# A change to a kernel

A Trainium2 kernel in Tile for eight cores. Each change is traced through the code before it is run; then its result is given, and at the end why.

## The inputs

From the reference program:

~~~python
D_MODEL = 1024
BATCH = 1
SEQ = 2048
DEPTH = 2
DEC_BATCH = 1
DEC_SEQ = 512
PAST_LEN = 128
MIX_WIDTH = D_MODEL
POOL_WIDTH = MIX_WIDTH // 2
ATTN_WIDTH = MIX_WIDTH - POOL_WIDTH
POOL_WINDOWS = (2, 4, 8, 16)
N_POOL_GROUPS = len(POOL_WINDOWS)
POOL_GROUP_DIM = POOL_WIDTH // N_POOL_GROUPS
DIFF_HEAD_DIM = 64
N_HEADS = ATTN_WIDTH // (2 * DIFF_HEAD_DIM)
V_HEAD_DIM = 2 * DIFF_HEAD_DIM
ROPE_THETA = 10000.0
Q_BLOCK = 128
NORM_EPS = 1e-6
SUBLN_EPS = 1e-5
IN_WIDTH = 2 * POOL_WIDTH + 4 * ATTN_WIDTH
SPLIT_POINTS = (POOL_WIDTH, 2 * POOL_WIDTH, 2 * POOL_WIDTH + ATTN_WIDTH,
                2 * POOL_WIDTH + 2 * ATTN_WIDTH, 2 * POOL_WIDTH + 3 * ATTN_WIDTH)
kernel_name = "hybrid_pool_diffattn_encoder"
_drawn_inputs = setup_float32
def setup_float32(seed: int = 0) -> dict:
    key = jax.random.key(0)
    ks = jax.random.split(key, 14)
    f32 = jnp.float32
    return {
        "x_prompt": jax.random.normal(ks[0], (BATCH, SEQ, D_MODEL), f32),
        "x_sample": jax.random.normal(ks[1], (DEC_BATCH, DEC_SEQ, D_MODEL), f32),
        "pre_norm_g": 1.0 + 0.02 * jax.random.normal(ks[2], (DEPTH, D_MODEL), f32),
        "w_in": jax.random.normal(ks[3], (DEPTH, D_MODEL, IN_WIDTH), f32) * D_MODEL ** -0.5,
        "pool_w": jax.random.normal(ks[4], (DEPTH, N_POOL_GROUPS, POOL_GROUP_DIM, POOL_GROUP_DIM), f32) * POOL_GROUP_DIM ** -0.5,
        "pool_scale": 1.0 + 0.02 * jax.random.normal(ks[5], (DEPTH, POOL_WIDTH), f32),
        "lambda_q1": 0.1 * jax.random.normal(ks[6], (DEPTH, DIFF_HEAD_DIM), f32),
        "lambda_k1": 0.1 * jax.random.normal(ks[7], (DEPTH, DIFF_HEAD_DIM), f32),
        "lambda_q2": 0.1 * jax.random.normal(ks[8], (DEPTH, DIFF_HEAD_DIM), f32),
        "lambda_k2": 0.1 * jax.random.normal(ks[9], (DEPTH, DIFF_HEAD_DIM), f32),
        "subln_g": 1.0 + 0.02 * jax.random.normal(ks[10], (DEPTH, V_HEAD_DIM), f32),
        "w_out": jax.random.normal(ks[11], (DEPTH, MIX_WIDTH, D_MODEL), f32) * MIX_WIDTH ** -0.5,
        "post_norm_g": 1.0 + 0.02 * jax.random.normal(ks[12], (DEPTH, D_MODEL), f32),
    }
def setup_float32(seed=0):
    import zlib
    import numpy as np
    out = dict(_drawn_inputs(seed))
    spreads = {}
    factors = {'pool_scale': 3.444, 'lambda_q2': 2.851, 'subln_g': 3.72, 'post_norm_g': 2.752}
    for name, (base, spread) in spreads.items():
        noise = np.random.default_rng([zlib.crc32(name.encode()), seed]).standard_normal(out[name].shape)
        drawn = base * np.exp(spread * noise) if base else spread * noise
        out[name] = __import__('jax').numpy.asarray(drawn.astype(out[name].dtype))
    for name, factor in factors.items():
        out[name] = (out[name] * factor).astype(out[name].dtype)
    return out
def setup_inputs():
    return {k: jnp.asarray(v).astype(jnp.bfloat16) for k, v in setup_float32(0).items()}
~~~

## The kernel

This version passes the check below.

~~~python
import math
from collections import deque
import ml_dtypes
import numpy as np
import concourse.bass as bass
from concourse import mybir
F32 = mybir.dt.float32
BF16 = mybir.dt.bfloat16
I32 = mybir.dt.int32
ACT = mybir.ActivationFunctionType
ALU = mybir.AluOpType
AX = mybir.AxisListType
D = 1024
DEPTH = 2
H = 4
TP = 256
TS = 64
TOK = TP + TS
VW = 516
GROUPS = [list(range(8))]
ROWS = {0: 128, 1: 128, 2: 64}
ZLO, ZHI = 1e-26, 1e26
LN_EPS = 1e-6
def input_shard_spec():
    ranks = ("core_a", "core_b", "hbm")
    return {"x_prompt": (None, ranks, None), "x_sample": (None, ranks, None)}
def _tables():
    inv = (10000.0 ** (-np.arange(0, 64, 2, dtype=np.float32) / np.float32(64))).astype(np.float32)
    dims = np.arange(128) % 32
    cs = np.zeros((8, 128, 2, TOK), np.float32)
    cnt = np.zeros((8, 4, TOK), np.float32)
    for r in range(8):
        pos = np.concatenate([r * TP + np.arange(TP), r * TS + np.arange(TS)]).astype(np.float32)
        ang = inv[dims][:, None] * pos[None, :]
        cs[r, :, 0] = np.cos(ang)
        cs[r, :, 1] = np.sin(ang)
        for g in range(4):
            w = 2 << g
            for lo_, n, s, t0 in ((0, TP, 2048, r * TP), (TP, TS, 512, r * TS)):
                t = t0 + np.arange(n)
                lo = np.clip(t - w // 2, 0, s)
                hi = np.clip(t - w // 2 + w, 0, s)
                cnt[r, g, lo_:lo_ + n] = 1.0 / (hi - lo)
    rot = np.zeros((128, 128), np.float32)
    for m in range(128):
        if m % 64 < 32:
            rot[m + 32, m] = -1.0
        else:
            rot[m - 32, m] = 1.0
    blk = np.zeros((128, 2), np.float32)
    blk[:64, 0] = 1.0
    blk[64:, 1] = 1.0
    consts = np.concatenate([rot, np.eye(128, dtype=np.float32), blk], axis=1)
    return cs, cnt, consts
class _Kernel:
    CH = {"A": (128, 320), "B": (0, 128)}
    def __init__(self, tc, ins, outs):
        self.tc, self.nc, self.ins, self.outs = tc, tc.nc, ins, outs
        cs, cnt, cm = _tables()
        self.cs_d = self.nc.inline_tensor(cs)
        self.cnt_d = self.nc.inline_tensor(cnt.astype(ml_dtypes.bfloat16))
        self.cm_d = self.nc.inline_tensor(cm.astype(ml_dtypes.bfloat16))
    def load_consts(self):
        nc, ins, pool = self.nc, self.ins, self.const
        self.x = pool.tile([128, 3, D], BF16, name="x")
        nc.sync.dma_start(out=self.x[:, 1, :], in_=ins["x_prompt"][0, 128:256, :])
        nc.sync.dma_start(out=self.x[0:64, 2, :], in_=ins["x_sample"][0, :, :])
        nc.sync.dma_start(out=self.x[:, 0, :], in_=ins["x_prompt"][0, 0:128, :])
        cb = pool.tile([128, 258], BF16, name="cb")
        nc.scalar.dma_start(out=cb[:], in_=self.cm_d[:, :])
        self.rot, self.ident = cb[:, 0:128], cb[:, 128:256]
        rows = pool.tile([32, 128], BF16, name="rows")
        nc.vector.memset(rows[:], 0.0)
        nc.scalar.dma_start(out=rows[0:16, :], in_=ins["pre_norm_g"].rearrange("l (a b) -> (l a) b", b=128))
        nc.scalar.dma_start(out=rows[16:24, :], in_=ins["pool_scale"].rearrange("l (a b) -> (l a) b", b=128))
        nc.scalar.dma_start(out=rows[24:26, :], in_=ins["subln_g"][:, :])
        self.w = {}
        self.load_w(0, ("k",))
        self.gpid = nc.gpsimd.partition_id()
        self.cs = pool.tile([128, 2, TOK], F32, name="cs")
        nc.gpsimd.dma_start(out=self.cs[:], in_=self.cs_d[bass.ds(self.gpid, 1), :, :, :].rearrange("o p a t -> p (o a) t"))
        self.load_w(0, ("v", "q", "u"))
        pg = self.ps_pj.tile([128, 32], BF16, name="pg", tag="pj")
        nc.tensor.transpose(pg[:], rows[:], self.ident[0:32, 0:32])
        self.gv = pool.tile([128, 32], F32, name="gv")
        nc.vector.tensor_copy(self.gv[:], pg[:])
        self.vl = pool.tile([128, 3, VW], BF16, name="vl")
        nc.gpsimd.memset(self.vl[:], 1.0)
        self.qz = pool.tile([128, H, 2, TOK], BF16, name="qz")
        nc.gpsimd.memset(self.qz[:], 0.0)
        self.ea = pool.tile([128, 10, 128], BF16, name="ea")
        nc.gpsimd.memset(self.ea[:], 0.0)
        self.nhalf = pool.tile([128, 1], F32, name="nhalf")
        nc.vector.memset(self.nhalf[:], -0.5)
        self.rz = pool.tile([128, DEPTH, 3, H, 2], F32, name="rz")
        nc.gpsimd.memset(self.rz[:], 1.0)
    def late_consts(self):
        nc, ins, pool = self.nc, self.ins, self.const
        lam4 = self.work.tile([128, 4, DEPTH * 64], BF16, name="lam4", tag="tt")
        for i, n in enumerate(("lambda_q1", "lambda_k1", "lambda_q2", "lambda_k2")):
            nc.sync.dma_start(out=lam4[:, i, :], in_=ins[n][:, :].rearrange("l d -> (l d)").partition_broadcast(128))
        self.cnt = pool.tile([128, 4, TOK], BF16, name="cnt")
        nc.gpsimd.dma_start(out=self.cnt[:], in_=self.cnt_d[bass.ds(self.gpid, 1), :, :].rearrange("o g t -> (o g t)").partition_broadcast(128))
        self.pw = pool.tile([128, DEPTH, 4, 128], BF16, name="pw")
        nc.sync.dma_start(out=self.pw[:], in_=ins["pool_w"].rearrange("l g c d -> c l g d"))
        self.load_postg(0)
        self.subg = pool.tile([128, DEPTH], F32, name="subg")
        prod = self.work.tile([128, 2, DEPTH, 64], F32, name="lprod", tag="tt")
        nc.vector.tensor_tensor(prod[:, 0], lam4[:, 0, :].rearrange("p (l d) -> p l d", l=DEPTH), lam4[:, 1, :].rearrange("p (l d) -> p l d", l=DEPTH), op=ALU.mult)
        nc.vector.tensor_tensor(prod[:, 1], lam4[:, 2, :].rearrange("p (l d) -> p l d", l=DEPTH), lam4[:, 3, :].rearrange("p (l d) -> p l d", l=DEPTH), op=ALU.mult)
        ls = pool.tile([128, 2, DEPTH], F32, name="ls")
        nc.vector.reduce_sum(ls[:], prod[:], axis=AX.X)
        le = pool.tile([128, 2, DEPTH], F32, name="le")
        nc.scalar.activation(le[:], ls[:], ACT.Exp)
        self.nlam = pool.tile([128, DEPTH], F32, name="nlam")
        nc.vector.tensor_tensor(self.nlam[:], le[:, 1], le[:, 0], op=ALU.subtract)
        for l in range(DEPTH):
            li = 0.8 - 0.6 * math.exp(-0.3 * l)
            nc.vector.tensor_scalar(self.nlam[:, l:l + 1], self.nlam[:, l:l + 1], -li, None, op0=ALU.add)
            nc.vector.tensor_scalar(self.subg[:, l:l + 1], self.gv[:, 24 + l:25 + l], 0.5 * (1.0 - li), None, op0=ALU.mult)
        self.pscale = pool.tile([128, DEPTH * 4], F32, name="pscale")
        nc.vector.tensor_scalar(self.pscale[:], self.gv[:, 16:24], 0.5, None, op0=ALU.mult)
    def load_postg(self, l):
        self.postg = self.const.tile([128, D], BF16, name="postg", tag="postg")
        self.nc.sync.dma_start(out=self.postg[:], in_=self.ins["post_norm_g"][l, :].partition_broadcast(128))
    def load_w(self, l, names, after=None):
        nc, ins = self.nc, self.ins
        cols = {"u": 0, "zp": 512, "q": 1024, "k": 1536, "v": 2048, "za": 2560}
        for n in names:
            t = self.wpool.tile([128, 8, 512], BF16, name="w_" + n, tag="w", bufs=6)
            if n in ("o0", "o1"):
                c = 512 * int(n[1])
                src = ins["w_out"][l, :, c:c + 512]
            else:
                src = ins["w_in"][l, :, cols[n]:cols[n] + 512]
            d = nc.sync.dma_start(out=t[:], in_=src.rearrange("(k p) n -> p k n", p=128))
            if after is not None:
                self.tc.add_manual_dep(d.ins, after.ins.name, mybir.DependencyInfo(mybir.DependencyClass.Sync, mybir.DependencyReason.DATA), reason="exchange first")
            self.w[n] = t
    def fill(self, us):
        if self.hold > 0:
            self.hold -= us + 0.55
            return
        self.debt += us
        while self.debt > 0 and self.fq:
            c = self.step(self.fq, True)
            self.debt = self.debt - c if c >= 0 else 0
    def step(self, q, stream=False):
        try:
            c = next(q[0])
        except StopIteration:
            q.popleft()
            return 0.0
        if c >= 0:
            return c
        if stream:
            self.hold = -c
            return -1.0
        w = -c
        while w > 0 and self.fq2:
            w -= max(0.0, self.step(self.fq2))
        return 0.0
    def drain(self):
        self.hold = self.debt = 0
        while self.fq:
            self.step(self.fq)
    def drain2(self):
        while self.fq2:
            self.step(self.fq2)
    def run(self, *gens):
        for g in gens:
            self.fq.append(g)
        self.drain()
    def rstd(self, out, mean, shift):
        self.nc.vector.tensor_scalar(out, mean, shift, None, op0=ALU.add)
        self.nc.gpsimd.tensor_tensor(out, out, self.nhalf[0:out.shape[0], :], op=ALU.pow)
    def stats(self, t, n, rs, me):
        nc = self.nc
        m = ROWS[t]
        s = slice(512 * n, 512 * n + 512)
        junk = self.work.tile([128, 512], BF16, name="junk", tag="junk")
        ms = self.small.tile([128, 1], F32, name="ms")
        nc.scalar.activation(junk[0:m], self.x[0:m, t, s], ACT.Square, scale=1.0 / 32.0, accum_out=ms[0:m])
        if n == 0:
            nc.vector.tensor_scalar(me[0:m], ms[0:m], LN_EPS, None, op0=ALU.add)
        else:
            self.rstd(rs[0:m], ms[0:m], me[0:m])
    def prenorm(self, l, t):
        nc = self.nc
        m = ROWS[t]
        if l == 0:
            rs = self.small.tile([128, 1], F32, name="rs")
            me = self.small.tile([128, 1], F32, name="me")
            self.stats(t, 0, rs, me)
            self.stats(t, 1, rs, me)
            self.prs[t] = rs
        h = self.work.tile([128, D], BF16, name="h", tag="h")
        nc.vector.tensor_scalar(h[0:m], self.x[0:m, t, :], self.prs[t][0:m], None, op0=ALU.mult)
        yield -0.6
        pt = self.ps_pj.tile([128, 8, 128], BF16, name="pt", tag="pj")
        for k in range(8):
            nc.tensor.transpose(pt[:, k, 0:m], h[0:m, k * 128:(k + 1) * 128], self.ident[0:m, 0:m])
        a, b = t * 128, t * 128 + m
        g = self.gv[:, 8 * l:8 * l + 8]
        nc.vector.tensor_tensor(self.hT[:, 0:5, a:b], pt[:, 0:5, 0:m], g[:, 0:5].unsqueeze(2).to_broadcast([128, 5, m]), op=ALU.mult)
        for k in range(5, 8):
            nc.scalar.mul(self.hT[:, k, a:b], pt[:, k, 0:m], g[:, k:k + 1])
        if t == 2:
            nc.vector.tensor_copy(self.hT[:, :, 320:384], self.hT[:, :, 256:320])
        yield -0.8
    def proj(self, n, j, a, b):
        ps = self.ps_pj.tile([128, TOK], F32, name="p" + n, tag="pj")[:, 0:b - a]
        for k in range(8):
            self.nc.tensor.matmul(ps, self.w[n][:, k, j * 128:(j + 1) * 128], self.hT[:, k, a:b], start=(k == 0), stop=(k == 7))
            if k % 2 and k < 7:
                yield (b - a) / 975.0
        return ps
    def rope1(self, n, j, a, b):
        nc = self.nc
        w = b - a
        ps = yield from self.proj(n, j, a, b)
        kb = self.work.tile([128, TOK], BF16, name="kb", bufs=3)[:, 0:w]
        nc.scalar.copy(kb, ps)
        t1 = self.work.tile([128, TOK], F32, name="t1", tag="f320", bufs=4)[:, 0:w]
        nc.vector.tensor_tensor(t1, ps, self.cs[:, 0, a:b], op=ALU.mult)
        return kb, t1
    def rope2(self, kb, t1, a, b, dsts):
        nc = self.nc
        w = b - a
        pr = self.ps_pj.tile([128, TOK], F32, name="pr", tag="pj")[:, 0:w]
        nc.tensor.matmul(pr, self.rot, kb, start=True, stop=True)
        t2 = self.work.tile([128, TOK], F32, name="t2", tag="f320", bufs=4)[:, 0:w]
        nc.vector.tensor_tensor(t2, pr, self.cs[:, 1, a:b], op=ALU.mult)
        r = None
        for p, lo, hi, d in dsts:
            r = nc.vector.tensor_tensor(d, t1[p, lo - a:hi - a], t2[p, lo - a:hi - a], op=ALU.add)
        return r
    def roped(self, n, a, b, dsts):
        prev = None
        for h in range(H):
            cur = yield from self.rope1(n, h, a, b)
            yield (b - a) / 975.0
            if prev is not None:
                self.rope2(*prev, a, b, dsts(h - 1))
                yield (b - a) / 1950.0
            prev = cur
        r = self.rope2(*prev, a, b, dsts(H - 1))
        yield (b - a) / 1950.0
        return r
    def gather(self, every, mine, stream):
        with self.tc.collective(replica_groups=GROUPS, shared_outs=[every], sems=1, stream=stream + self.sfx) as cc:
            (recv,) = cc.sems
            cc.remote_dma_broadcast_einops(every, mine, remote_sem=recv, repeat="R p f -> S p R f")
            cc.wait_inc(recv, 16, acquire=[every])
    def layer_tiles(self):
        self.hT = self.lay.tile([128, 8, 384], BF16, name="hT")
        self.u = self.lay.tile([128, 4, TOK + 32], BF16, name="u")
        self.ed = self.lay.tile([128, 128], BF16, name="ed")
    def span(self, chunks):
        return min(self.CH[c][0] for c in chunks), max(self.CH[c][1] for c in chunks)
    def k_part(self, chunks):
        a, b = self.span(chunks)
        kl = {c: self.lay.tile([128, H, self.CH[c][1] - self.CH[c][0]], BF16, name="kl" + c) for c in chunks}
        yield from self.roped("k", a, b, lambda h: [(slice(0, 128), *self.CH[c], kl[c][:, h, :]) for c in chunks])
        self.kl = kl
        self.k_gather(chunks[0])
    def k_gather(self, c):
        w = self.CH[c][1] - self.CH[c][0]
        self.kt[c] = self.big.tile([128, 8, H, w], BF16, name="kt" + c, bufs=2 if c == "A" else 1)
        self.gather(self.kt[c][:].rearrange("p r h t -> p r (h t)"), self.kl[c][:].rearrange("p h t -> p (h t)"), "k" + c)
    def v_part(self, c):
        nc = self.nc
        for t in ((1, 2) if c == "A" else (0,)):
            ps = self.ps_pj.tile([128, 512], F32, name="pv", tag="pj")
            for k in range(8):
                nc.tensor.matmul(ps[:], self.hT[:, k, t * 128:(t + 1) * 128], self.w["v"][:, k, :], start=(k == 0), stop=(k == 7))
                if k % 2 and k < 7:
                    yield 0.52
            self.v_last = nc.vector.tensor_copy(self.vl[:, t, :].rearrange("p (h e) -> p h e", h=H)[:, :, 0:128], ps[:].rearrange("p (h e) -> p h e", h=H))
            yield 0.52
        n = 2 if c == "A" else 1
        self.va[c] = self.big.tile([128, 8, n * VW], BF16, name="va" + c, bufs=n)
        self.gather(self.va[c][:], self.vl[:, 1:3, :].rearrange("p t f -> p (t f)") if c == "A" else self.vl[:, 0, :], "v" + c)
    def fix_sample(self):
        self.kts = self.lay.tile([128, H, 8, TS], BF16, name="kts")
        self.nc.vector.tensor_copy(self.kts[:].rearrange("p h r t -> p r h t"), self.kt["A"][:, :, :, 128:192])
        va = self.va["A"]
        self.nc.vector.tensor_copy(va[64:128, 0:8:2, VW:], va[64:128, 1:8:2, VW:])
    def q_part(self, chunks):
        a, b = self.span(chunks)
        yield from self.roped("q", a, b, lambda h: [(slice(64 * c, 64 * c + 64), a, b, self.qz[64 * c:64 * c + 64, h, c, a:b]) for c in range(2)])
    def u_part(self, chunks):
        nc = self.nc
        a, b = self.span(chunks)
        for g in range(4):
            ps = yield from self.proj("u", g, a, b)
            hi = min(b, TP)
            nc.scalar.copy(self.u[:, g, 8 + a:8 + hi], ps[:, 0:hi - a])
            if b > TP:
                nc.scalar.copy(self.u[:, g, 24 + TP:24 + TP + TS], ps[:, TP - a:b - a])
            yield (b - a) / 975.0
    def edges(self):
        ed = self.ed[:].rearrange("p (g s e) -> p g s e", g=4, s=4)
        for i, o in enumerate((8, TP, 24 + TP, 16 + TP + TS)):
            self.nc.vector.tensor_copy(ed[:, :, i, :], self.u[:, :, o:o + 8])
        self.gather(self.ea[:, 1:9, :], self.ed[:], "e")
    def halos(self):
        eng, ea = self.nc.gpsimd, self.ea
        eg = lambda d, i: ea[:, bass.ds(self.gpid + d, 1), :].rearrange("p o (g s e) -> p (o g) s e", g=4, s=4)[:, :, i, :]
        eng.tensor_copy(self.u[:, :, 0:8], eg(0, 1))
        eng.tensor_copy(self.u[:, :, 8 + TP:16 + TP], eg(2, 0))
        eng.tensor_copy(self.u[:, :, 16 + TP:24 + TP], eg(0, 3))
        eng.tensor_copy(self.u[:, :, 24 + TOK:32 + TOK], eg(2, 2))
    def pool(self, l):
        nc, u = self.nc, self.u
        self.halos()
        yield 0.0
        n = TOK + 32
        df = self.work.tile([128, 4, TOK], BF16, name="df", bufs=1)
        cur, off, step = u, 0, 1
        for g in range(4):
            nxt = self.work.tile([128, 4 - g, n], BF16, name="s%d" % g, tag="s%d" % (g % 2), bufs=1)
            n -= step
            nc.vector.tensor_tensor(nxt[:, :, 0:n], cur[:, off:, 0:n], cur[:, off:, step:step + n], op=ALU.add)
            w = 2 << g
            for a, b, k in ((0, TP, 8), (TP, TOK, 24)):
                o = a + k - w // 2
                nc.vector.tensor_tensor(df[:, g, a:b], nxt[:, 0, o:o + b - a], self.cnt[:, g, a:b], op=ALU.mult)
            cur, off, step = nxt, 1, step * 2
            yield 0.0
        for a, b, k in ((0, TP, 8), (TP, TOK, 24)):
            nc.vector.tensor_tensor(df[:, :, a:b], df[:, :, a:b], u[:, :, a + k:b + k], op=ALU.subtract)
        yield -1.0
        for g in range(4):
            ps = self.ps_pj.tile([128, TOK], F32, name="po", tag="pj")
            nc.tensor.matmul(ps[:], self.pw[:, l, g, :], df[:, g, :], start=True, stop=True)
            nc.vector.scalar_tensor_tensor(self.mix[:, g, :], ps[:], self.pscale[:, 4 * l + g:4 * l + g + 1], self.szp[:, g, :], op0=ALU.mult, op1=ALU.mult)
            yield 0.16
    def silu(self, n):
        nc = self.nc
        out = self.lay.tile([128, 4, TOK], BF16, name="s" + n)
        setattr(self, "s" + n, out)
        for j in range(4):
            ps = yield from self.proj(n, j, 0, TOK)
            th = self.work.tile([128, TOK], F32, name="th", tag="f320", bufs=4)
            nc.scalar.activation(th[:], ps, ACT.Tanh, scale=0.5)
            nc.vector.scalar_tensor_tensor(out[:, j, :], th[:], 1.0, ps, op0=ALU.add, op1=ALU.mult)
            yield TOK / 975.0
    def finish_head(self, l, h, t, av):
        nc = self.nc
        m = ROWS[t]
        r = self.rz[0:m, l, t, h, :]
        nc.vector.reciprocal(r, av[0:m, :, 128])
        o1 = self.work.tile([128, 128], F32, name="o1")
        nc.vector.tensor_scalar(o1[0:m], av[0:m, 1, 0:128], r[:, 1:2], self.nlam[0:m, l:l + 1], op0=ALU.mult, op1=ALU.mult)
        o = self.work.tile([128, 128], F32, name="o", bufs=3)
        nc.vector.scalar_tensor_tensor(o[0:m], av[0:m, 0, 0:128], r[:, 0:1], o1[0:m], op0=ALU.mult, op1=ALU.add)
        ms = self.small.tile([128, 1], F32, name="ms2")
        jk = self.work.tile([128, 128], BF16, name="jk")
        nc.vector.tensor_tensor_reduce(jk[0:m], o[0:m], o[0:m], 1.0 / 128.0, 0.0, op0=ALU.mult, op1=ALU.add, accum_out=ms[0:m])
        rs = self.small.tile([128, 1], F32, name="rs2")
        self.rstd(rs[0:m], ms[0:m], 1e-5)
        def tail():
            on = self.work.tile([128, 128], BF16, name="on", bufs=12)
            nc.vector.tensor_scalar(on[0:m], o[0:m], rs[0:m], None, op0=ALU.mult)
            self.on[h, t] = on
        self.later.append([2, tail])
    def tick(self, all=False):
        for e in list(self.later):
            e[0] -= 1
            if all or e[0] <= 0:
                e[1]()
                self.later.remove(e)
    def mixin(self, l, t):
        nc = self.nc
        m = ROWS[t]
        self.tick(True)
        pt = self.ps_pj.tile([128, 4, 128], BF16, name="pm", tag="pj")
        for h in range(H):
            nc.tensor.transpose(pt[:, h, 0:m], self.on[h, t][0:m, :], self.ident[0:m, 0:m])
        s = slice(t * 128, t * 128 + m)
        nc.vector.scalar_tensor_tensor(self.mix[:, 4:8, s], pt[:, :, 0:m], self.subg[:, l:l + 1], self.sza[:, :, s], op0=ALU.mult, op1=ALU.mult)
        yield -0.6
    def units(self, ts):
        for t in ts:
            for h in range(H):
                if t == 2:
                    yield t, h, 0, True
                else:
                    for i in range(8):
                        yield t, h, i, i == 7
    def scores(self, u):
        nc = self.nc
        t, h, i, _ = u
        sc = self.ps_sc.tile([128, 512], F32, name="sc", tag="sc")
        if t == 2:
            for j in range(4):
                nc.tensor.matmul(sc[:, j * 128:(j + 1) * 128], self.kts[:, h, 2 * j:2 * j + 2, :].rearrange("p r t -> p (r t)"), self.qz[:, h, :, TP:TOK], start=True, stop=True)
        else:
            for e in range(2):
                k = self.kt["AB"[i // 4]][:, 2 * (i % 4) + e, h, 0:128]
                nc.tensor.matmul(sc[:, e * 256:(e + 1) * 256], k, self.qz[:, h, :, t * 128:(t + 1) * 128], start=True, stop=True)
        pt = self.work.tile([128, 512], BF16, name="pT", bufs=4)
        nc.scalar.activation(pt[:], sc[:], ACT.Exp, scale=0.125)
        return pt
    def values(self, u, pt):
        nc = self.nc
        t, h, i, last = u
        if t == 2:
            av = self.ps_av.tile([128, 2, 129], F32, name="av", tag="av")
            for j in range(4):
                for c in range(2):
                    nc.tensor.matmul(av[0:64, c, :], pt[:, j * 128 + c * 64:j * 128 + c * 64 + 64], self.va["A"][:, 2 * j, VW + h * 129:VW + h * 129 + 129], start=(j == 0 and c == 0), stop=(j == 3), skip_group_check=True)
            return av
        if i == 0:
            self.av = self.ps_av.tile([128, 2, 129], F32, name="av", tag="av")
        for e in range(2):
            va = self.va["AB"[i // 4]][:, 2 * (i % 4) + e, h * 129:h * 129 + 129]
            for c in range(2):
                nc.tensor.matmul(self.av[:, c, :], pt[:, e * 256 + c * 128:e * 256 + c * 128 + 128], va, start=(i == 0 and e == 0 and c == 0), stop=(i == 7 and e == 1), skip_group_check=True)
        return self.av
    def stream(self, l, ts, pace, hooks):
        us = list(self.units(ts))
        pts = [self.scores(us[0]), self.scores(us[1])]
        for n, u in enumerate(us):
            if n + 2 < len(us):
                pts.append(self.scores(us[n + 2]))
            self.fill(pace[u[0]])
            av = self.values(u, pts[n])
            self.tick()
            if u[3]:
                self.finish_head(l, u[1], u[0], av)
                if u[1] == H - 1 and u[0] in hooks:
                    hooks[u[0]]()
    def outproj(self, l, t):
        nc, x = self.nc, self.x
        m = ROWS[t]
        me = self.small.tile([128, 1], F32, name="me")
        rs = self.small.tile([128, 1], F32, name="rs")
        ys = []
        for n in range(2):
            y = self.ps_pj.tile([128, 512], F32, name="y", tag="pj")
            for k in range(8):
                nc.tensor.matmul(y[0:m], self.mix[:, k, t * 128:t * 128 + m], self.w["o%d" % n][:, k, :], start=(k == 0), stop=(k == 7))
                if k % 2 and k < 7:
                    yield 0.52
            junk = self.work.tile([128, 512], BF16, name="junk", tag="junk")
            ms = self.small.tile([128, 1], F32, name="ms")
            nc.scalar.activation(junk[0:m], y[0:m], ACT.Square, scale=1.0 / 32.0, accum_out=ms[0:m])
            if n == 0:
                nc.vector.tensor_scalar(me[0:m], ms[0:m], LN_EPS, None, op0=ALU.add)
            else:
                self.rstd(rs[0:m], ms[0:m], me[0:m])
            ys.append(y)
            yield 0.52
        yield -1.3
        last = l + 1 == DEPTH
        if not last:
            prs = self.small.tile([128, 1], F32, name="prs", bufs=6)
            pme = self.small.tile([128, 1], F32, name="pme")
            self.prs[t] = prs
        for n in range(2):
            s = slice(512 * n, 512 * n + 512)
            tt = self.work.tile([128, 512], F32, name="tt")
            nc.vector.scalar_tensor_tensor(tt[0:m], ys[n][0:m], rs[0:m], self.postg[0:m, s], op0=ALU.mult, op1=ALU.mult)
            nc.vector.tensor_tensor(x[0:m, t, s], tt[0:m], x[0:m, t, s], op=ALU.add)
            if last:
                self.final(t, n)
            else:
                self.stats(t, n, prs, pme)
        yield -2.5
    def final(self, t, n):
        m = ROWS[t]
        s = slice(512 * n, 512 * n + 512)
        fin = self.wpool.tile([128, 8, 512], BF16, name="fin", tag="w", bufs=6)
        self.gather(fin[0:m], self.x[0:m, t, s], "f%d" % n)
        if t < 2:
            dst = self.outs[0][0, :, s].rearrange("(r t p) d -> p t r d", r=8, t=2)[:, t]
        else:
            dst = self.outs[1][0, :, s].rearrange("(r p) d -> p r d", r=8)
        self.nc.sync.dma_start(out=dst, in_=fin[0:m])
    def body(self):
        tc = self.tc
        self.sfx = ""
        self.fq, self.fq2, self.later, self.hold, self.debt = deque(), deque(), [], 0, 0
        self.kt, self.va, self.on, self.prs = {}, {}, {}, {}
        eng = mybir.EngineType
        with tc.sbuf_pool(name="const", bufs=1) as self.const, tc.sbuf_pool(name="wts", bufs=1) as self.wpool, \
                tc.sbuf_pool(name="lay", bufs=1) as self.lay, tc.sbuf_pool(name="big", bufs=1) as self.big, \
                tc.sbuf_pool(name="work", bufs=2) as self.work, tc.sbuf_pool(name="small", bufs=4) as self.small, \
                tc.psum_pool(name="pj", bufs=3) as self.ps_pj, tc.psum_pool(name="sc", bufs=3) as self.ps_sc, \
                tc.psum_pool(name="av", bufs=2) as self.ps_av, tc.manual_schedule(engines={eng.PE, eng.Activation, eng.DVE}):
            self.load_consts()
            self.layer_tiles()
            self.run(self.prenorm(0, 1), self.prenorm(0, 2), self.prenorm(0, 0))
            self.run(self.k_part("AB"), self.v_part("A"))
            self.k_gather("B")
            self.run(self.v_part("B"), self.q_part("AB"), self.u_part("AB"))
            self.load_w(0, ("zp", "za"), after=self.v_last)
            self.late_consts()
            self.edges()
            for l in range(DEPTH):
                last = l + 1 == DEPTH
                self.mix = self.lay.tile([128, 8, TOK], BF16, name="mix")
                self.load_w(l, ("o0", "o1"))
                self.fix_sample()
                self.fq.extend((self.silu("zp"), self.silu("za"), self.pool(l)))
                def after1(l=l, last=last):
                    for t in (2, 1):
                        self.fq.append(self.mixin(l, t))
                        self.fq.append(self.outproj(l, t))
                    if not last:
                        self.fq.append(self.next_a(l + 1))
                self.stream(l, (2, 1, 0), {2: 0.35, 1: 0.35, 0: 0.5}, {1: after1})
                if last:
                    self.run(self.mixin(l, 0), self.outproj(l, 0))
                else:
                    self.drain()
                    self.fq2.extend((self.q_part("A"), self.u_part("A")))
                    self.run(self.mixin(l, 0), self.outproj(l, 0))
                    self.load_w(l + 1, ("zp", "za"))
                    self.load_postg(l + 1)
                    self.run(self.prenorm(l + 1, 0), self.k_part("B"), self.v_part("B"))
                    self.drain2()
                    self.run(self.q_part("B"), self.u_part("B"))
                    self.edges()
    def next_a(self, l):
        self.load_w(l, ("k", "v", "q", "u"))
        self.layer_tiles()
        yield from self.prenorm(l, 2)
        yield from self.prenorm(l, 1)
        yield from self.k_part("A")
        yield from self.v_part("A")
def kernel(tc, ins, outs):
    _Kernel(tc, ins, outs).body()
~~~

## The check

Each version is built for the chip and then run in the instruction-level simulator with its race detector on. The run must end, and the outputs must be finite and agree with the reference within bounds. A version can fail by a data race, a semaphore race, a deadlock, NaN or inf, wrong values, a read of memory that it has not written, or a refusal by the build. The simulator fills memory that was never written with NaN and refuses most reads of bytes that still belong to an earlier tile. Tile gives a tile its slot at its first write; tiles of one tag take their slots in the order in which the code first writes them, while other ready work may be reordered; a deadlock over slots is found when the kernel is built. The race detector takes semaphore waits and drains, with what follows from them, as order. Queue order serves between TensorE's matmuls and transposes, except in the row-tile case below; on another engine it does not order a compute instruction's write after an earlier compute instruction's read, whatever the distance. It also counts as data races, when nothing orders them, two engines on one PSUM bank and 32-partition quadrant, reads included; two matmuls from different row tiles of one tiling mode into one bank and quadrant; and two Pool instructions in which different Q7 cores both read or both write the same 16 partitions, the cores being counted from each operand's start partition. A wait on an engine's compute instruction covers its earlier compute instructions. Most reads of SBUF or PSUM bytes last written under another tensor's name are refused, padding included.

## Change 1, to the kernel above

~~~diff
--- before.py
+++ after.py
@@ -20,7 +20,7 @@
 GROUPS = [list(range(8))]
 ROWS = {0: 128, 1: 128, 2: 64}
 ZLO, ZHI = 1e-26, 1e26
-LN_EPS = 1e-6
+LN_EPS, SUB_EPS = 1e-6, 1e-5
 def input_shard_spec():
     ranks = ("core_a", "core_b", "hbm")
     return {"x_prompt": (None, ranks, None), "x_sample": (None, ranks, None)}
@@ -66,11 +66,10 @@
         nc.sync.dma_start(out=self.x[:, 1, :], in_=ins["x_prompt"][0, 128:256, :])
         nc.sync.dma_start(out=self.x[0:64, 2, :], in_=ins["x_sample"][0, :, :])
         nc.sync.dma_start(out=self.x[:, 0, :], in_=ins["x_prompt"][0, 0:128, :])
+        rows = pool.tile([32, 128], BF16, name="rows")
         cb = pool.tile([128, 258], BF16, name="cb")
         nc.scalar.dma_start(out=cb[:], in_=self.cm_d[:, :])
         self.rot, self.ident = cb[:, 0:128], cb[:, 128:256]
-        rows = pool.tile([32, 128], BF16, name="rows")
-        nc.vector.memset(rows[:], 0.0)
         nc.scalar.dma_start(out=rows[0:16, :], in_=ins["pre_norm_g"].rearrange("l (a b) -> (l a) b", b=128))
         nc.scalar.dma_start(out=rows[16:24, :], in_=ins["pool_scale"].rearrange("l (a b) -> (l a) b", b=128))
         nc.scalar.dma_start(out=rows[24:26, :], in_=ins["subln_g"][:, :])
@@ -81,19 +80,22 @@
         nc.gpsimd.dma_start(out=self.cs[:], in_=self.cs_d[bass.ds(self.gpid, 1), :, :, :].rearrange("o p a t -> p (o a) t"))
         self.load_w(0, ("v", "q", "u"))
         pg = self.ps_pj.tile([128, 32], BF16, name="pg", tag="pj")
-        nc.tensor.transpose(pg[:], rows[:], self.ident[0:32, 0:32])
-        self.gv = pool.tile([128, 32], F32, name="gv")
-        nc.vector.tensor_copy(self.gv[:], pg[:])
-        self.vl = pool.tile([128, 3, VW], BF16, name="vl")
-        nc.gpsimd.memset(self.vl[:], 1.0)
-        self.qz = pool.tile([128, H, 2, TOK], BF16, name="qz")
-        nc.gpsimd.memset(self.qz[:], 0.0)
-        self.ea = pool.tile([128, 10, 128], BF16, name="ea")
-        nc.gpsimd.memset(self.ea[:], 0.0)
         self.nhalf = pool.tile([128, 1], F32, name="nhalf")
         nc.vector.memset(self.nhalf[:], -0.5)
+        self.qz = pool.tile([128, H, 2, TOK], BF16, name="qz")
+        nc.vector.memset(self.qz[:], 0.0)
+        self.vl = pool.tile([128, 3, VW], BF16, name="vl")
+        nc.vector.memset(self.vl[:], 1.0)
+        self.ea = pool.tile([128, 10, 128], BF16, name="ea")
+        nc.vector.memset(self.ea[:], 0.0)
         self.rz = pool.tile([128, DEPTH, 3, H, 2], F32, name="rz")
-        nc.gpsimd.memset(self.rz[:], 1.0)
+        nc.vector.memset(self.rz[:], 1.0)
+        warm = self.ps_av.tile([128, 512], F32, name="warm", tag="av")
+        for i in range(10):
+            nc.tensor.matmul(warm[:], self.qz[:, 0, 0, 0:128], self.qz[:, 0:4, 0, 0:128], start=True, stop=True)
+        nc.tensor.transpose(pg[:, 0:26], rows[0:26, :], self.ident[0:26, 0:26])
+        self.gv = pool.tile([128, 32], F32, name="gv")
+        nc.vector.tensor_copy(self.gv[:, 0:26], pg[:, 0:26])
     def late_consts(self):
         nc, ins, pool = self.nc, self.ins, self.const
         lam4 = self.work.tile([128, 4, DEPTH * 64], BF16, name="lam4", tag="tt")
@@ -167,44 +169,48 @@
     def drain2(self):
         while self.fq2:
             self.step(self.fq2)
+        self.flush_pend()
     def run(self, *gens):
         for g in gens:
             self.fq.append(g)
         self.drain()
-    def rstd(self, out, mean, shift):
-        self.nc.vector.tensor_scalar(out, mean, shift, None, op0=ALU.add)
-        self.nc.gpsimd.tensor_tensor(out, out, self.nhalf[0:out.shape[0], :], op=ALU.pow)
-    def stats(self, t, n, rs, me):
+    def rstd(self, out, mean, eps, part=None):
+        eng = self.nc.gpsimd
+        if part is None:
+            eng.tensor_scalar(out, mean, eps, None, op0=ALU.add)
+        else:
+            eng.tensor_scalar(out, mean, eps, part, op0=ALU.add, op1=ALU.add)
+        eng.tensor_tensor(out, out, self.nhalf[0:out.shape[0], :], op=ALU.pow)
+    def square(self, src, m, acc):
+        junk = self.work.tile([128, 512], BF16, name="junk", tag="junk")
+        self.nc.scalar.activation(junk[0:m], src, ACT.Square, scale=1.0 / 32.0, accum_out=acc)
+    def start_norms(self):
+        nc, x = self.nc, self.x
+        for t in (1, 2, 0):
+            m = ROWS[t]
+            rs = self.small.tile([128, 1], F32, name="prs", bufs=6)
+            ms = self.small.tile([128, 2], F32, name="ms")
+            junk = self.work.tile([128, D], BF16, name="junk0", tag="h")
+            if t == 2:
+                nc.vector.tensor_tensor_reduce(junk[0:m], x[0:m, t, :], x[0:m, t, :], 1.0 / D, 0.0, op0=ALU.mult, op1=ALU.add, accum_out=ms[0:m, 0:1])
+            else:
+                nc.scalar.activation(junk[0:m], x[0:m, t, :], ACT.Square, scale=1.0 / 32.0, accum_out=ms[0:m, 0:1])
+            self.rstd(rs[0:m], ms[0:m, 0:1], LN_EPS)
+            self.prs[t] = rs
+    def prenorm(self, l, t):
         nc = self.nc
         m = ROWS[t]
-        s = slice(512 * n, 512 * n + 512)
-        junk = self.work.tile([128, 512], BF16, name="junk", tag="junk")
-        ms = self.small.tile([128, 1], F32, name="ms")
-        nc.scalar.activation(junk[0:m], self.x[0:m, t, s], ACT.Square, scale=1.0 / 32.0, accum_out=ms[0:m])
-        if n == 0:
-            nc.vector.tensor_scalar(me[0:m], ms[0:m], LN_EPS, None, op0=ALU.add)
-        else:
-            self.rstd(rs[0:m], ms[0:m], me[0:m])
-    def prenorm(self, l, t):
-        nc = self.nc
-        m = ROWS[t]
-        if l == 0:
-            rs = self.small.tile([128, 1], F32, name="rs")
-            me = self.small.tile([128, 1], F32, name="me")
-            self.stats(t, 0, rs, me)
-            self.stats(t, 1, rs, me)
-            self.prs[t] = rs
         h = self.work.tile([128, D], BF16, name="h", tag="h")
         nc.vector.tensor_scalar(h[0:m], self.x[0:m, t, :], self.prs[t][0:m], None, op0=ALU.mult)
-        yield -0.6
+        yield -0.4
         pt = self.ps_pj.tile([128, 8, 128], BF16, name="pt", tag="pj")
         for k in range(8):
             nc.tensor.transpose(pt[:, k, 0:m], h[0:m, k * 128:(k + 1) * 128], self.ident[0:m, 0:m])
         a, b = t * 128, t * 128 + m
         g = self.gv[:, 8 * l:8 * l + 8]
-        nc.vector.tensor_tensor(self.hT[:, 0:5, a:b], pt[:, 0:5, 0:m], g[:, 0:5].unsqueeze(2).to_broadcast([128, 5, m]), op=ALU.mult)
         for k in range(5, 8):
             nc.scalar.mul(self.hT[:, k, a:b], pt[:, k, 0:m], g[:, k:k + 1])
+        nc.vector.tensor_tensor(self.hT[:, 0:5, a:b], pt[:, 0:5, 0:m], g[:, 0:5].unsqueeze(2).to_broadcast([128, 5, m]), op=ALU.mult)
         if t == 2:
             nc.vector.tensor_copy(self.hT[:, :, 320:384], self.hT[:, :, 256:320])
         yield -0.8
@@ -212,9 +218,15 @@
         ps = self.ps_pj.tile([128, TOK], F32, name="p" + n, tag="pj")[:, 0:b - a]
         for k in range(8):
             self.nc.tensor.matmul(ps, self.w[n][:, k, j * 128:(j + 1) * 128], self.hT[:, k, a:b], start=(k == 0), stop=(k == 7))
+            if k == 3:
+                self.flush_pend()
             if k % 2 and k < 7:
                 yield (b - a) / 975.0
         return ps
+    def flush_pend(self):
+        if self.pend is not None:
+            f, self.pend = self.pend, None
+            f()
     def rope1(self, n, j, a, b):
         nc = self.nc
         w = b - a
@@ -235,18 +247,15 @@
         for p, lo, hi, d in dsts:
             r = nc.vector.tensor_tensor(d, t1[p, lo - a:hi - a], t2[p, lo - a:hi - a], op=ALU.add)
         return r
-    def roped(self, n, a, b, dsts):
-        prev = None
+    def roped(self, n, a, b, dsts, after=None):
         for h in range(H):
-            cur = yield from self.rope1(n, h, a, b)
+            kb, t1 = yield from self.rope1(n, h, a, b)
+            def rest(h=h, kb=kb, t1=t1):
+                self.rope2(kb, t1, a, b, dsts(h))
+                if h == H - 1 and after is not None:
+                    after()
+            self.pend = rest
             yield (b - a) / 975.0
-            if prev is not None:
-                self.rope2(*prev, a, b, dsts(h - 1))
-                yield (b - a) / 1950.0
-            prev = cur
-        r = self.rope2(*prev, a, b, dsts(H - 1))
-        yield (b - a) / 1950.0
-        return r
     def gather(self, every, mine, stream):
         with self.tc.collective(replica_groups=GROUPS, shared_outs=[every], sems=1, stream=stream + self.sfx) as cc:
             (recv,) = cc.sems
@@ -261,9 +270,8 @@
     def k_part(self, chunks):
         a, b = self.span(chunks)
         kl = {c: self.lay.tile([128, H, self.CH[c][1] - self.CH[c][0]], BF16, name="kl" + c) for c in chunks}
-        yield from self.roped("k", a, b, lambda h: [(slice(0, 128), *self.CH[c], kl[c][:, h, :]) for c in chunks])
         self.kl = kl
-        self.k_gather(chunks[0])
+        yield from self.roped("k", a, b, lambda h: [(slice(0, 128), *self.CH[c], kl[c][:, h, :]) for c in chunks], lambda: self.k_gather(chunks[0]))
     def k_gather(self, c):
         w = self.CH[c][1] - self.CH[c][0]
         self.kt[c] = self.big.tile([128, 8, H, w], BF16, name="kt" + c, bufs=2 if c == "A" else 1)
@@ -274,16 +282,19 @@
             ps = self.ps_pj.tile([128, 512], F32, name="pv", tag="pj")
             for k in range(8):
                 nc.tensor.matmul(ps[:], self.hT[:, k, t * 128:(t + 1) * 128], self.w["v"][:, k, :], start=(k == 0), stop=(k == 7))
+                if k == 1:
+                    self.flush_pend()
                 if k % 2 and k < 7:
                     yield 0.52
-            self.v_last = nc.vector.tensor_copy(self.vl[:, t, :].rearrange("p (h e) -> p h e", h=H)[:, :, 0:128], ps[:].rearrange("p (h e) -> p h e", h=H))
+            self.v_last = nc.scalar.copy(self.vl[:, t, :].rearrange("p (h e) -> p h e", h=H)[:, :, 0:128], ps[:].rearrange("p (h e) -> p h e", h=H))
             yield 0.52
         n = 2 if c == "A" else 1
         self.va[c] = self.big.tile([128, 8, n * VW], BF16, name="va" + c, bufs=n)
         self.gather(self.va[c][:], self.vl[:, 1:3, :].rearrange("p t f -> p (t f)") if c == "A" else self.vl[:, 0, :], "v" + c)
-    def fix_sample(self):
+    def fix_k(self):
         self.kts = self.lay.tile([128, H, 8, TS], BF16, name="kts")
         self.nc.vector.tensor_copy(self.kts[:].rearrange("p h r t -> p r h t"), self.kt["A"][:, :, :, 128:192])
+    def fix_v(self):
         va = self.va["A"]
         self.nc.vector.tensor_copy(va[64:128, 0:8:2, VW:], va[64:128, 1:8:2, VW:])
     def q_part(self, chunks):
@@ -330,7 +341,11 @@
             yield 0.0
         for a, b, k in ((0, TP, 8), (TP, TOK, 24)):
             nc.vector.tensor_tensor(df[:, :, a:b], df[:, :, a:b], u[:, :, a + k:b + k], op=ALU.subtract)
-        yield -1.0
+        self.df = df
+        yield 0.0
+    def pool_mix(self, l):
+        nc, df = self.nc, self.df
+        self.flush_pend()
         for g in range(4):
             ps = self.ps_pj.tile([128, TOK], F32, name="po", tag="pj")
             nc.tensor.matmul(ps[:], self.pw[:, l, g, :], df[:, g, :], start=True, stop=True)
@@ -359,7 +374,7 @@
         jk = self.work.tile([128, 128], BF16, name="jk")
         nc.vector.tensor_tensor_reduce(jk[0:m], o[0:m], o[0:m], 1.0 / 128.0, 0.0, op0=ALU.mult, op1=ALU.add, accum_out=ms[0:m])
         rs = self.small.tile([128, 1], F32, name="rs2")
-        self.rstd(rs[0:m], ms[0:m], 1e-5)
+        self.rstd(rs[0:m], ms[0:m], SUB_EPS)
         def tail():
             on = self.work.tile([128, 128], BF16, name="on", bufs=12)
             nc.vector.tensor_scalar(on[0:m], o[0:m], rs[0:m], None, op0=ALU.mult)
@@ -371,16 +386,19 @@
             if all or e[0] <= 0:
                 e[1]()
                 self.later.remove(e)
-    def mixin(self, l, t):
+    def mixin(self, l, t, heads):
         nc = self.nc
         m = ROWS[t]
-        self.tick(True)
+        self.flush_pend()
+        lo, n = heads[0], len(heads)
+        while any((h, t) not in self.on for h in heads):
+            self.tick()
         pt = self.ps_pj.tile([128, 4, 128], BF16, name="pm", tag="pj")
-        for h in range(H):
-            nc.tensor.transpose(pt[:, h, 0:m], self.on[h, t][0:m, :], self.ident[0:m, 0:m])
+        for h in heads:
+            nc.tensor.transpose(pt[:, h - lo, 0:m], self.on.pop((h, t))[0:m, :], self.ident[0:m, 0:m])
         s = slice(t * 128, t * 128 + m)
-        nc.vector.scalar_tensor_tensor(self.mix[:, 4:8, s], pt[:, :, 0:m], self.subg[:, l:l + 1], self.sza[:, :, s], op0=ALU.mult, op1=ALU.mult)
-        yield -0.6
+        nc.vector.scalar_tensor_tensor(self.mix[:, 4 + lo:4 + lo + n, s], pt[:, 0:n, 0:m], self.subg[:, l:l + 1], self.sza[:, lo:lo + n, s], op0=ALU.mult, op1=ALU.mult)
+        yield -0.5
     def units(self, ts):
         for t in ts:
             for h in range(H):
@@ -430,45 +448,57 @@
             self.tick()
             if u[3]:
                 self.finish_head(l, u[1], u[0], av)
-                if u[1] == H - 1 and u[0] in hooks:
-                    hooks[u[0]]()
-    def outproj(self, l, t):
+                if (u[0], u[1]) in hooks:
+                    hooks[u[0], u[1]]()
+    def out_mm(self, t, ks):
+        m = ROWS[t]
+        if ks[0] == 0:
+            self.y[t] = [None, None]
+        for n in range(2):
+            if ks[0] == 0:
+                self.y[t][n] = self.ps_pj.tile([128, 512], F32, name="y", tag="pj")
+            for i, k in enumerate(ks):
+                self.nc.tensor.matmul(self.y[t][n][0:m], self.mix[:, k, t * 128:t * 128 + m], self.w["o%d" % n][:, k, :], start=(k == 0), stop=(k == 7))
+                if i % 2:
+                    yield 0.52
+            if ks[-1] == 7:
+                if n == 0:
+                    self.oms[t] = self.small.tile([128, 2], F32, name="oms")
+                self.square(self.y[t][n][0:m], m, self.oms[t][0:m, n:n + 1])
+    def out_norm(self, l, t):
         nc, x = self.nc, self.x
         m = ROWS[t]
-        me = self.small.tile([128, 1], F32, name="me")
         rs = self.small.tile([128, 1], F32, name="rs")
-        ys = []
-        for n in range(2):
-            y = self.ps_pj.tile([128, 512], F32, name="y", tag="pj")
-            for k in range(8):
-                nc.tensor.matmul(y[0:m], self.mix[:, k, t * 128:t * 128 + m], self.w["o%d" % n][:, k, :], start=(k == 0), stop=(k == 7))
-                if k % 2 and k < 7:
-                    yield 0.52
-            junk = self.work.tile([128, 512], BF16, name="junk", tag="junk")
-            ms = self.small.tile([128, 1], F32, name="ms")
-            nc.scalar.activation(junk[0:m], y[0:m], ACT.Square, scale=1.0 / 32.0, accum_out=ms[0:m])
-            if n == 0:
-                nc.vector.tensor_scalar(me[0:m], ms[0:m], LN_EPS, None, op0=ALU.add)
-            else:
-                self.rstd(rs[0:m], ms[0:m], me[0:m])
-            ys.append(y)
-            yield 0.52
-        yield -1.3
+        self.rstd(rs[0:m], self.oms[t][0:m, 1:2], LN_EPS, self.oms[t][0:m, 0:1])
+        yield -1.8
         last = l + 1 == DEPTH
-        if not last:
-            prs = self.small.tile([128, 1], F32, name="prs", bufs=6)
-            pme = self.small.tile([128, 1], F32, name="pme")
-            self.prs[t] = prs
         for n in range(2):
             s = slice(512 * n, 512 * n + 512)
             tt = self.work.tile([128, 512], F32, name="tt")
-            nc.vector.scalar_tensor_tensor(tt[0:m], ys[n][0:m], rs[0:m], self.postg[0:m, s], op0=ALU.mult, op1=ALU.mult)
+            nc.vector.scalar_tensor_tensor(tt[0:m], self.y[t][n][0:m], rs[0:m], self.postg[0:m, s], op0=ALU.mult, op1=ALU.mult)
             nc.vector.tensor_tensor(x[0:m, t, s], tt[0:m], x[0:m, t, s], op=ALU.add)
             if last:
                 self.final(t, n)
-            else:
-                self.stats(t, n, prs, pme)
-        yield -2.5
+            yield -1.2
+        if not last:
+            prs = self.small.tile([128, 1], F32, name="prs", bufs=6)
+            pms = self.small.tile([128, 2], F32, name="pms")
+            self.prs[t] = prs
+            for n in range(2):
+                self.square(x[0:m, t, 512 * n:512 * n + 512], m, pms[0:m, n:n + 1])
+            self.rstd(prs[0:m], pms[0:m, 1:2], LN_EPS, pms[0:m, 0:1])
+            yield -2.0
+    def outproj(self, l, t):
+        yield from self.mixin(l, t, range(H))
+        yield from self.out_mm(t, range(8))
+        yield from self.out_norm(l, t)
+    def out_early(self, l, t):
+        yield from self.mixin(l, t, range(H - 1))
+        yield from self.out_mm(t, range(7))
+    def out_late(self, l, t):
+        yield from self.mixin(l, t, [H - 1])
+        yield from self.out_mm(t, [7])
+        yield from self.out_norm(l, t)
     def final(self, t, n):
         m = ROWS[t]
         s = slice(512 * n, 512 * n + 512)
@@ -483,7 +513,8 @@
         tc = self.tc
         self.sfx = ""
         self.fq, self.fq2, self.later, self.hold, self.debt = deque(), deque(), [], 0, 0
-        self.kt, self.va, self.on, self.prs = {}, {}, {}, {}
+        self.kt, self.va, self.on, self.prs, self.y, self.oms = {}, {}, {}, {}, {}, {}
+        self.pend = None
         eng = mybir.EngineType
         with tc.sbuf_pool(name="const", bufs=1) as self.const, tc.sbuf_pool(name="wts", bufs=1) as self.wpool, \
                 tc.sbuf_pool(name="lay", bufs=1) as self.lay, tc.sbuf_pool(name="big", bufs=1) as self.big, \
@@ -492,38 +523,46 @@
                 tc.psum_pool(name="av", bufs=2) as self.ps_av, tc.manual_schedule(engines={eng.PE, eng.Activation, eng.DVE}):
             self.load_consts()
             self.layer_tiles()
+            self.start_norms()
             self.run(self.prenorm(0, 1), self.prenorm(0, 2), self.prenorm(0, 0))
             self.run(self.k_part("AB"), self.v_part("A"))
             self.k_gather("B")
-            self.run(self.v_part("B"), self.q_part("AB"), self.u_part("AB"))
+            self.run(self.v_part("B"), self.u_part("AB"))
+            self.edges()
             self.load_w(0, ("zp", "za"), after=self.v_last)
+            self.run(self.q_part("AB"))
+            self.fix_k()
+            self.flush_pend()
             self.late_consts()
-            self.edges()
             for l in range(DEPTH):
                 last = l + 1 == DEPTH
                 self.mix = self.lay.tile([128, 8, TOK], BF16, name="mix")
                 self.load_w(l, ("o0", "o1"))
-                self.fix_sample()
-                self.fq.extend((self.silu("zp"), self.silu("za"), self.pool(l)))
+                self.fix_v()
+                self.fq.extend((self.silu("zp"), self.pool(l), self.silu("za"), self.pool_mix(l), self.outproj(l, 2)))
                 def after1(l=l, last=last):
-                    for t in (2, 1):
-                        self.fq.append(self.mixin(l, t))
-                        self.fq.append(self.outproj(l, t))
+                    self.fq.append(self.outproj(l, 1))
                     if not last:
                         self.fq.append(self.next_a(l + 1))
-                self.stream(l, (2, 1, 0), {2: 0.35, 1: 0.35, 0: 0.5}, {1: after1})
+                hooks = {(1, H - 1): after1, (0, H - 2): lambda l=l: self.fq.append(self.out_early(l, 0))}
+                self.stream(l, (2, 1, 0), {2: 0.5, 1: 0.5, 0: 0.5}, hooks)
+                self.drain()
                 if last:
-                    self.run(self.mixin(l, 0), self.outproj(l, 0))
+                    self.run(self.out_late(l, 0))
                 else:
-                    self.drain()
                     self.fq2.extend((self.q_part("A"), self.u_part("A")))
-                    self.run(self.mixin(l, 0), self.outproj(l, 0))
+                    self.run(self.out_late(l, 0))
                     self.load_w(l + 1, ("zp", "za"))
                     self.load_postg(l + 1)
-                    self.run(self.prenorm(l + 1, 0), self.k_part("B"), self.v_part("B"))
+                    self.run(self.prenorm(l + 1, 0))
+                    self.flush_pend()
+                    self.run(self.k_part("B"), self.v_part("B"))
                     self.drain2()
-                    self.run(self.q_part("B"), self.u_part("B"))
+                    self.run(self.u_part("B"))
                     self.edges()
+                    self.run(self.q_part("B"))
+                    self.fix_k()
+                    self.flush_pend()
     def next_a(self, l):
         self.load_w(l, ("k", "v", "q", "u"))
         self.layer_tiles()
~~~

### Trace

1. The hunks in order.
   - `SUB_EPS` is named.
   - `load_consts`: the `rows` memset goes, the transpose covers 26 rows, the memsets move to `nc.vector`, and ten `warm` matmuls into tag `av` are added.
   - `rstd` runs wholly on GpSimd with an optional `part`; `square` and `start_norms` replace `stats`.
   - `prenorm`: ScalarE and VectorE evacuation are swapped.
   - `proj`, `v_part` and `drain2` call `flush_pend`; `roped` stores its second half in `self.pend`.
   - `k_part` gathers from the deferred closure; the `vl` copy moves to ScalarE.
   - `fix_sample` splits in two, `pool` splits off `pool_mix`, and `mixin` takes heads.
   - `outproj` splits into `out_mm`, `out_norm`, `out_early` and `out_late`, with `self.y[t]` held between them.
   - `body` is reordered, with hooks keyed by tile and head.

2. Constants. Is anything of `rows` or `gv` read unwritten? DMAs fill rows 0 to 25 (16 + 8 + 2). The transpose reads `rows[0:26, :]` and writes `pg[:, 0:26]`, an even count of 2-byte elements; the copy reads those 26 columns. Later reads are `gv` columns 0 to 15, 16 to 23, and 24 and 25. All are written.

3. `warm` is [128, 512] F32, 2 KiB, one bank of tag `av`. Banks total 3 + 3 + 2 = 8, as before. Its operands come from `qz`, zeroed one line earlier: 128 stationary columns and 4 × 128 = 512 moving ones. No instruction reads `warm`, and its slot passes on after the last matmul. Closed.

4. `rstd` on GpSimd: `mean`, `part` and `out` are [m, 1] columns of `small` tiles in SBUF. The Trainium skill's PSUM page bars GpSimd from PSUM, and no PSUM operand occurs here. The two Pool instructions have the same partitions on both sides, so each core works on its own 16. `nhalf` is written before the first use.

5. The ScalarE copy into `vl` reads PSUM and writes bf16 into SBUF, which is legal. Columns 128 of each head keep the 1.0 of the memset, now on VectorE, and Tile tracks that dependency. The evacuation in `prenorm` uses the same two engines on one bank; Tile serializes the pair.

6. Can `while any((h, t) not in self.on ...)` in `mixin` spin for ever while code is generated? For t = 2, `outproj(l, 2)` stands behind `silu("zp")`, which alone yields 4 × 4 × 320/975 ≈ 5.2 at 0.5 per unit, over ten units. The four t = 2 units have finished their heads by then, so `later` or `on` holds them. For `out_early`, the hook at (0, 2) fires after `finish_head` of heads 0 to 2. For `out_late`, head 3 is finished before `drain`. It ends each time.

7. `roped`: does the deferred half get lost? `self.pend` is overwritten at the end of each head, but the next head's `proj` flushes at k == 3. The last head's is flushed by `v_part` at k == 1, by the next `proj`, by `pool_mix` or `mixin`, or explicitly in `body`. For "k" the closure runs the gather after the final `rope2`. Before layer 0's stream, `self.flush_pend()` follows `fix_k`, so `qz` of head 3 is written before `scores`.

8. Slots of tag `pj`, bufs 3, in the ordinary case. During head h + 1's `proj`, `ps` is live and at k == 3 `rope2` allocates `pr` and writes it while `ps` is incomplete. That needs two slots at once. Formerly `rope2` came after `rope1` had emitted both readers of `ps`, so one slot sufficed. In `run(self.k_part("AB"), ...)` nothing else holds `pj`, so two of three suffice.

9. Where do other holders overlap? `out_early(0, 0)` runs `out_mm(t, range(7))`, which allocates `y` twice and leaves both live: 2 of 3 slots. After `self.drain()`, `fq2` gets `q_part("A")` and `u_part("A")`, and `run(self.out_late(l, 0))` begins. This is the l = 0 path.

10. `mixin` takes the third slot as `pm`, with its reader emitted, then yields -0.5. `step` runs `fq2` until 0.5 is spent. `q_part("A")` has a = 128, b = 320, so each yield is 192/975 ≈ 0.197. Three steps run: k = 1, k = 3 (with `pend` None, flushed in `mixin`) and k = 5 of head 0. Its `ps` takes the slot that `pm` frees through its already emitted `scalar_tensor_tensor`. So far it moves.

11. `out_mm(t, [7])` has one matmul per half, so `i % 2` never yields. Both squares are emitted. `out_norm` emits `rstd` and yields -1.8, before either `scalar_tensor_tensor` that reads `self.y[t][n]`. Both `y` tiles therefore remain live.

12. Does 1.8 reach the flush? Step 1: k = 6, 7, `kb`, `t1`, `self.pend = rest`; 1.603 left. Step 2: head 1's `ps` takes the third slot, which head 0's readers free; it yields at k = 1; 1.406 left. Step 3: k = 2, 3, then `flush_pend` and `rope2`, which writes `pr` with tag `pj`. Live now: `y` 0, `y` 1, head 1's `ps`. No slot is free.

13. Can any of the three be released first? Under `tc.manual_schedule` TensorE, ScalarE and VectorE keep the written order. Head 1's `ps` needs matmuls k = 4 to 7, which stand behind the `pr` matmul on TensorE. Each `y` needs its VectorE `scalar_tensor_tensor`, emitted after the yield returns, behind `t2`, which reads `pr`. So `pr` waits for a `y` release, that release waits behind `t2`, and `t2` waits for `pr`: a closed cycle. The budget is fixed by generator arithmetic, so no timing avoids it.

14. Remaining places. `fix_k` runs after the `kt["A"]` gather and the kts readers of layer 0, with Tile ordering the reuse. In the last layer `fq2` is empty during `out_late`, so the cycle does not recur there. `junk0` in tag `h` has the size of `h`.

15. Weighing: the only fault found is the slot cycle in tag `pj` between `out_norm`'s held `y` pair and the `rope2` moved inside `proj`. It is certain on every schedule and is met when the kernel is built, before any simulated access. The forecast is a deadlock over slots.

Verdict before the run: it deadlocks (chance of passing: 4 in 100).

### Result

The version deadlocked.

~~~text
concourse.bass_interp.DeadlockException: Deadlock detected!
Tile postg_1886 (needed by I-1887, InstDMACopy from kernel.py::127) is waiting for a slot of tag 'postg' (without tag= or offset=, a tile's tag is its name) of pool 'const' (bufs=1); all of that tag's slots are held by postg_516.
Tile pr_1766 (needed by I-1767, InstMatmult from kernel.py::243) is waiting for a slot of tag 'pj' of pool 'pj' (bufs=3); all of that tag's slots are held by pq_1761, y_1717, y_1725.
Tile w_o0_2123 (needed by I-2124, InstDMACopy from kernel.py::138) is waiting for a slot of tag 'w' of pool 'wts' (bufs=6); all of that tag's slots are held by w_k_1548, w_q_1552, w_u_1554, w_v_1550, w_za_1884, w_zp_1882.
If the tiles on a line above must be live at the same time, raise bufs= for their tag or give some of them another tag.
Core 0, ins I-1769, InstTensorTensor from kernel.py::245 deadlocked waiting for instruction I-1767, InstMatmult from kernel.py::243 to complete in instruction I-1769
Core 0, ins I-1770, InstTensorTensor from kernel.py::248 deadlocked waiting for instruction I-1769, InstTensorTensor from kernel.py::245 to complete in instruction I-1770
Core 0, ins I-1771, InstTensorTensor from kernel.py::248 deadlocked waiting for instruction I-1769, InstTensorTensor from kernel.py::245 to complete in instruction I-1771
Core 0, ins I-1771, InstTensorTensor from kernel.py::248 deadlocked waiting for instruction I-1770, InstTensorTensor from kernel.py::248 to start in instruction I-1771
Core 0, ins I-1772, InstMatmult from kernel.py::220 deadlocked waiting for instruction I-1767, InstMatmult from kernel.py::243 to start in instruction I-1772
Core 0, ins I-1773, InstMatmult from kernel.py::220 deadlocked waiting for instruction I-1772, InstMatmult from kernel.py::220 to start in instruction I-1773
Core 0, ins I-1774, InstMatmult from kernel.py::220 deadlocked waiting for instruction I-1773, InstMatmult from kernel.py::220 to start in instruction I-1774
[cut]
~~~

## Trying a fix

Steps 12 and 13 found this: `pr_1766` at line 243 waits for tag `pj`, whose three slots are `pq_1761`, `y_1717` and `y_1725`. `pr` needs a slot outside `pj`; tag `sc` fits, since each tile's readers are emitted before the next allocation there.

~~~diff
--- before.py
+++ after.py
@@ -240,5 +240,5 @@
         nc = self.nc
         w = b - a
-        pr = self.ps_pj.tile([128, TOK], F32, name="pr", tag="pj")[:, 0:w]
+        pr = self.ps_sc.tile([128, TOK], F32, name="pr", tag="sc")[:, 0:w]
         nc.tensor.matmul(pr, self.rot, kb, start=True, stop=True)
         t2 = self.work.tile([128, TOK], F32, name="t2", tag="f320", bufs=4)[:, 0:w]
~~~

With both `y` tiles held, `q_part` now needs only one `pj` slot. `pr` takes 1280 bytes of a 2 KiB `sc` bank, so the total stays 3 + 3 + 2 banks. Every `sc` and `pr` reader follows its writer at once, so no new slot cycle closes. The `postg` and `w_o0` waits should follow the first cycle away. The risk left is a fault in the rest of the large change, hidden because the run stopped early. Chance of passing: 80 in 100.

The patched version passed the check.

The run confirms that moving `pr` to tag `sc` ends the slot cycle, and that the rest of change 1 passes in the simulator; the patched version was not run on a chip. This cures the fault and keeps the flush at `k == 3`. It gives up the separation of the two tags: `pr` now takes turns with the score tiles, so a later score tile may have to wait for the VectorE read of `pr`.

## Why change 1 failed

The rule is the pool line `tc.psum_pool(name="pj", bufs=3)`: a tile gets a slot of its tag at its first write, and a held slot comes free only after the tile's last use. On engines that keep the written order, a use can never come while it stands behind the waiting instruction on its engine, or behind an instruction that depends on that one, if the slot it would free is the one waited for and no other slot of the tag can come free first.

The passing kernel also held two `y` tiles at `yield -1.3`, but its `rope2` came after both readers of `ps`, so one slot served in turn.

The build stops while the instructions are being ordered, so nothing reaches a chip.

The trace in hindsight. The forecast was right. Steps 8 to 13 decided it and hold, and steps 12 and 13 name the very holders in the message. Recounted, 1.8 less 0.197 gives 1.603, then 1.406, and the flush falls in the third step.

A detail of step 3 is false: `qz` is zeroed several lines before `warm`, with the memsets of `vl`, `ea` and `rz` between, not one line earlier; its conclusion stands. The result confirms the cycle at layer 0, and the patched version passes with the changes that steps 2 to 7 examined.

To carry over. When a deferred allocation is moved inside another tile's accumulation, recount the tag's live slots at every yield where other generators run, including tiles those generators hold with readers not yet emitted.
